# A change to a kernel

A Trainium2 kernel in raw Bass for eight cores. Each change is traced through the code before it is run; then its result is given, and at the end why.

## The inputs

From the reference program:

~~~python
D_MODEL = 1024
BATCH = 8
SEQ = 4096
DEPTH = 1
CHUNK = 64
SUB = 16
N_SUB = CHUNK // SUB
HG_DK = 128
HG_HEADS = D_MODEL // HG_DK
HG_DV = D_MODEL // HG_HEADS
HG_WIDTH = HG_HEADS * HG_DK
HG_VWIDTH = HG_HEADS * HG_DV
CONV_WIDTH = D_MODEL
CONV_TAPS = 31
FFN_HIDDEN = -(-8 * D_MODEL // (3 * 256)) * 256
DEEPNORM_ALPHA = (2 * DEPTH) ** 0.25
DEEPNORM_BETA = (8 * DEPTH) ** -0.25
LN_EPS = 1e-5
IN_WIDTH = 2 * HG_WIDTH + 2 * HG_VWIDTH + 2 * CONV_WIDTH + 2 * D_MODEL
IN_SPLITS = [HG_WIDTH,
             2 * HG_WIDTH,
             2 * HG_WIDTH + HG_VWIDTH,
             2 * HG_WIDTH + 2 * HG_VWIDTH,
             2 * HG_WIDTH + 2 * HG_VWIDTH + CONV_WIDTH,
             2 * HG_WIDTH + 2 * HG_VWIDTH + 2 * CONV_WIDTH,
             2 * HG_WIDTH + 2 * HG_VWIDTH + 2 * CONV_WIDTH + D_MODEL]
kernel_name = "hgrn2_conformer_conv_gated_hybrid"
def setup_inputs(seed: int = 0) -> dict:
    key = jax.random.key(seed)
    ks = jax.random.split(key, 20)
    f32 = jnp.float32
    def nrm(k, shape, scale):
        return jax.random.normal(k, shape, f32) * scale
    return {
        "x": jax.random.normal(ks[0], (BATCH, SEQ, D_MODEL), f32),
        "w_in": nrm(ks[1], (DEPTH, D_MODEL, IN_WIDTH), D_MODEL ** -0.5),
        "lb_param": nrm(ks[2], (DEPTH + 1, HG_WIDTH), 0.1),
        "hg_norm_g": 1.0 + nrm(ks[3], (DEPTH, HG_DV), 0.01),
        "w_hg_out": nrm(ks[4], (DEPTH, HG_VWIDTH, D_MODEL), HG_VWIDTH ** -0.5),
        "conv_w": nrm(ks[5], (DEPTH, CONV_TAPS, CONV_WIDTH), CONV_TAPS ** -0.5),
        "conv_b": nrm(ks[6], (DEPTH, CONV_WIDTH), 0.01),
        "conv_ln_g": 1.0 + nrm(ks[7], (DEPTH, CONV_WIDTH), 0.01),
        "conv_ln_b": nrm(ks[8], (DEPTH, CONV_WIDTH), 0.01),
        "w_conv_out": nrm(ks[9], (DEPTH, CONV_WIDTH, D_MODEL), CONV_WIDTH ** -0.5),
        "w_out": nrm(ks[10], (DEPTH, D_MODEL, D_MODEL), D_MODEL ** -0.5 * DEEPNORM_BETA),
        "ln1_g": 1.0 + nrm(ks[11], (DEPTH, D_MODEL), 0.01),
        "ln1_b": nrm(ks[12], (DEPTH, D_MODEL), 0.01),
        "w_ffn_in": nrm(ks[13], (DEPTH, D_MODEL, 2 * FFN_HIDDEN), D_MODEL ** -0.5),
        "w_ffn_out": nrm(ks[14], (DEPTH, FFN_HIDDEN, D_MODEL), FFN_HIDDEN ** -0.5 * DEEPNORM_BETA),
        "ln2_g": 1.0 + nrm(ks[15], (DEPTH, D_MODEL), 0.01),
        "ln2_b": nrm(ks[16], (DEPTH, D_MODEL), 0.01),
    }
~~~

## The kernel

This version passes the check below. Parts that the changes do not touch are left out, as marked.

~~~python
import numpy as np
from contextlib import ExitStack
import concourse.bass as bass
import concourse.mybir as mybir
from concourse.bass_utils import run_bass_kernel_spmd
F32 = mybir.dt.float32
BF16 = mybir.dt.bfloat16
AF = mybir.ActivationFunctionType
ALU = mybir.AluOpType
D = 1024
NH = 8
FFN = 2816
NJJ = FFN // 128
TAPS = 31
IN_W = 8192
ALPHA = 2.0 ** 0.25
LN_EPS = 1e-5
RMS_EPS = LN_EPS * 128.0
N_CORES = 8
SEQ = 4096
TS = 512
NST = SEQ // TS
GRAN = 256
ACT_SETS = {AF.Tanh: "A", AF.Silu: "A", AF.Ln: "B", AF.Exp: "B", AF.Sigmoid: "C"}
XLAT = 0.40
ACT_PEN = 2.6
ACT_HOLD = 0.0
DMA_RATE = 220000.0
class Prog:
    ENGS = ("pe", "act", "dve", "pool", "sp")
    SAME_SYNC = ("act", "dve", "pool")
    def __init__(self):
        self.ops = []
        self.lastw = {}
        self.readers = {}
        self.dsem_count = {}
        self.dsem_last = {}
        self.epoch = 0
    def add(self, eng, fn, reads=(), writes=(), dsem=None, dur=0.3, lat=0.0, tbl=None, nbytes=0, after=()):
        i = len(self.ops)
        deps = set(after)
        for r in reads:
            w = self.lastw.get(r)
            if w is not None:
                deps.add(w)
        for w_ in writes:
            lw = self.lastw.get(w_)
            if lw is not None:
                deps.add(lw)
            deps.update(self.readers.get(w_, ()))
        for r in reads:
            self.readers.setdefault(r, []).append(i)
        for w_ in writes:
            self.lastw[w_] = i
            self.readers[w_] = []
        deps.discard(i)
        op = dict(eng=eng, fn=fn, deps=deps, dsem=dsem, sig=False, dval=None, ep=self.epoch,
                  dur=dur, lat=lat, tbl=tbl, nbytes=nbytes)
        if dsem is not None:
            if dsem in self.dsem_last:
                deps.add(self.dsem_last[dsem])
            self.dsem_last[dsem] = i
            self.dsem_count[dsem] = self.dsem_count.get(dsem, 0) + 16
            op["dval"] = self.dsem_count[dsem]
        self.ops.append(op)
        return i
    def list_schedule(self):
        ops = self.ops
        n = len(ops)
        body = [i for i in range(n) if ops[i]["fn"] is not None]
        tailops = [i for i in range(n) if ops[i]["fn"] is None]
        succ = [[] for _ in range(n)]
        indeg = [0] * n
        for i in body:
            for d in ops[i]["deps"]:
                succ[d].append(i)
                indeg[i] += 1
        blev = [0.0] * n
        for i in reversed(body):
            m = 0.0
            for j in succ[i]:
                if blev[j] > m:
                    m = blev[j]
            op = ops[i]
            blev[i] = m + op["dur"] + op["lat"] + op["nbytes"] / DMA_RATE
        ready_t = [0.0] * n
        finish = [0.0] * n
        eng_free = {e: 0.0 for e in self.ENGS}
        dma_free = 0.0
        cur_tbl = None
        ready = {e: [] for e in self.ENGS}
        for i in body:
            if indeg[i] == 0:
                ready[ops[i]["eng"]].append(i)
        order = []
        left = len(body)
        while left:
            best = None
            for e in self.ENGS:
                lst = ready[e]
                if not lst:
                    continue
                if e == "act":
                    t_e = max(eng_free[e], min([ready_t[i] + (
                        ACT_HOLD if ops[i]["tbl"] not in (None, cur_tbl) else 0.0) for i in lst]))
                else:
                    t_e = max(eng_free[e], min([ready_t[i] for i in lst]))
                if best is None or t_e < best[0]:
                    best = (t_e, e)
            t_e, e = best
            lst = ready[e]
            cands = [i for i in lst if ready_t[i] <= t_e + 1e-9]
            if e == "act":
                now = [i for i in cands if ops[i]["tbl"] in (None, cur_tbl)]
                cands = now or cands
                i = max(cands, key=lambda q: (blev[q] - (ACT_PEN if (ops[q]["tbl"] not in (None, cur_tbl)) else 0.0), -q))
            else:
                i = max(cands, key=lambda q: (blev[q], -q))
            lst.remove(i)
            op = ops[i]
            dur = op["dur"]
            if e == "act" and op["tbl"] is not None and op["tbl"] != cur_tbl:
                dur += 1.3
                cur_tbl = op["tbl"]
            eng_free[e] = t_e + dur
            if op["dsem"] is not None:
                dma_free = max(dma_free, t_e + dur) + op["nbytes"] / DMA_RATE
                finish[i] = dma_free + op["lat"]
            else:
                finish[i] = t_e + dur + op["lat"]
            order.append(i)
            left -= 1
            for j in succ[i]:
                indeg[j] -= 1
                lat = 0.0 if ops[j]["eng"] == e and op["dsem"] is None else XLAT
                if finish[i] + lat > ready_t[j]:
                    ready_t[j] = finish[i] + lat
                if indeg[j] == 0:
                    ready[ops[j]["eng"]].append(j)
        order += tailops
        remap = {old: new for new, old in enumerate(order)}
        newops = [ops[i] for i in order]
        for op in newops:
            op["deps"] = {remap[d] for d in op["deps"]}
        self.ops = newops
        self.est_makespan = max(finish) if finish else 0.0
    def finalize(self):
        ops = self.ops
        for op in ops:
            keep = set()
            latest = {}
            for d in op["deps"]:
                dop = ops[d]
                if dop["dsem"] is not None:
                    keep.add(d)
                elif dop["eng"] != op["eng"] or op["eng"] in self.SAME_SYNC:
                    if d > latest.get(dop["eng"], -1):
                        latest[dop["eng"]] = d
            for d in latest.values():
                ops[d]["sig"] = True
                keep.add(d)
            op["deps"] = keep
        cnt = {}
        for op in ops:
            if op["dsem"] is None and op["sig"]:
                k = (op["eng"], op["ep"])
                cnt[k] = cnt.get(k, 0) + 1
                op["sval"] = cnt[k]
        self.max_sval = max(cnt.values()) if cnt else 0
        waited = {e: {} for e in self.ENGS}
        for op in ops:
            need = {}
            for d in op["deps"]:
                dop = ops[d]
                if dop["dsem"] is not None:
# ... lines 176 to 182 left out
            for key, val in need.items():
                if val > w.get(key, 0):
                    w[key] = val
                    waits.append((key, val))
            op["waits"] = waits
    def emit(self, block, esems, dsems):
        handles = {"pe": block.tensor, "act": block.scalar, "dve": block.vector,
                   "pool": block.gpsimd, "sp": block.sync}
        for ename in self.ENGS:
# ... lines 192 to 194 left out
            def body(eng, myops=myops, ename=ename):
                for op in myops:
                    for (kind, k), val in op["waits"]:
                        eng.wait_ge(dsems[k] if kind == "d" else esems[k], val)
                    if op["fn"] is None:
                        continue
                    inst = op["fn"](eng)
                    if op["dsem"] is not None:
                        inst.then_inc(dsems[op["dsem"]], 16)
                    elif op["sig"]:
                        inst.then_inc(esems[(ename, op["ep"])], 1)
            handles[ename](body)
class V:
    def __init__(self, ap, k):
        self.ap = ap
        self.k = k
    def r(self, pat, **kw):
        return V(self.ap.rearrange(pat, **kw), self.k)
    def bc(self, axis, shape):
        return V(self.ap.unsqueeze(axis).broadcast_to(shape), self.k)
class Tl:
    def __init__(self, nc, name, base, off, shape, dt):
        assert off % GRAN == 0
        self.esz = 4 if dt == F32 else 2
        n = 1
        for s in shape:
            n *= s
        self.bytes = n * self.esz
        self.off = off
        self.h = nc.alloc_sbuf_tensor_at("sb_" + name, [128] + list(shape), dt, offset=base + off)
        self.idx = np.arange(n).reshape(shape)
        self.cache = {}
    def __getitem__(self, sl):
        if not isinstance(sl, tuple):
            sl = (sl,)
        tag = str(sl)
        if tag not in self.cache:
            e = (self.off + self.idx[sl].ravel() * self.esz) // GRAN
            self.cache[tag] = [("m", int(g)) for g in np.unique(e)]
        return V(self.h[(slice(None),) + sl], self.cache[tag])
    def all(self):
        return self[tuple(slice(None) for _ in self.idx.shape)]
def fsz(ap):
    n = 1
    for d in ap.shape[1:]:
        n *= d
    return n
NPP = 64
NCST = 128 + 4 + TS
def build_nc():
    nc = bass.Bass("TRN2", target_bir_lowering=False)
    def din(name, shape):
        return nc.dram_tensor(name, shape, F32, kind="ExternalInput").ap()
    x_d = din("x", [SEQ, D])
    xt_d = din("xt", [NST, 128, 8 * TS])
    w1_d = din("w1", [NH, 6, 128, 1024])
    tp_d = din("tp", [8, 4, 128, 2048])
    wm_d = din("wm", [8, 128, 4 * 1024])
    wo_d = din("w_out", [D, D])
    f1_d = din("wf1", [NJJ, 128, 2048])
    f2_d = din("w_ffn_out", [FFN, D])
    pp_d = din("pp", [128, NPP])
    lnp_d = din("lnp", [128, 4, D])
    cst_d = din("cst", [128, NCST])
    out_d = nc.dram_tensor("out", [SEQ, D], F32, kind="ExternalOutput").ap()
    yD = nc.dram_tensor("yD", [8, 128, SEQ], F32, kind="Internal").ap()
    onD = nc.dram_tensor("onD", [128, NH, SEQ], BF16, kind="Internal").ap()
    mxD = nc.dram_tensor("mxD", [NST, 128, 8, TS], BF16, kind="Internal").ap()
    f1D = nc.dram_tensor("f1D", [NJJ, 128, 2048], BF16, kind="Internal").ap()
    P = Prog()
    es = ExitStack()
    with es:
        base = (nc.sbuf_base + 255) // 256 * 256
        room = nc.sbuf_usable_end - base
        K = 1024
        def tile(name, off, shape, dt):
            t = Tl(nc, name, base, int(off), shape, dt)
            assert t.off + t.bytes <= room, (name, t.off + t.bytes, room)
            return t
        class Bump:
            def __init__(self, at, end):
                self.at, self.end = int(at), int(end)
            def __call__(self, name, shape, dt):
                t = tile(name, self.at, shape, dt)
                self.at += (t.bytes + GRAN - 1) // GRAN * GRAN
                assert self.at <= self.end, (name, self.at, self.end)
                return t
        top = room // GRAN * GRAN
        c = Bump(0, 7 * K)
        identB = c("identB", [128], BF16)
        ones128 = c("ones128", [128], BF16)
        ones1024 = c("ones1024", [128], BF16)
        cst = c("cst", [NCST], F32)
        pp = c("pp", [NPP], F32)
        lbt = c("lbt", [4, NH], F32)
        st6 = [c(f"st{i}", [12], F32) for i in range(2)]
        mvs = [c(f"mv{i}", [2], F32) for i in range(2)]
        lgs = [c(f"lg{i}", [1], F32) for i in range(2)]
        rss = [c(f"rs{i}", [1], F32) for i in range(2)]
        mask = cst[0:128]
        e_rms = cst[128:129]
        e_ln = cst[129:130]
        e_ln4 = cst[130:131]
        scanmask = cst[132:132 + TS]
        xT = tile("xT", 7 * K, [NST, 8, TS], BF16)
        b = Bump(71 * K, top)
        NW = 10
        Wr = [b(f"W{i}", [8, 128], BF16) for i in range(NW)]
        Tp = [b(f"Tp{i}", [8, 2, 128], BF16) for i in range(4)]
        U2 = b("U2", [129, 32], BF16)
        Y2 = b("Y2", [32, 128], F32)
        YT = [b(f"YT{i}", [1024], F32) for i in range(4)]
        conv_end = b.at
        F = [[b(f"F{i}_{p}", [TS], F32) for i in range(4)] for p in range(2)]
# ... lines 309 to 324 left out
        NY = 11
# ... lines 326 to 332 left out
        un = [b2(f"un{i}", [8, TS], BF16) for i in range(2)]
        on = b2("on", [8, TS], BF16)
        wj = [tile(f"wj{i}", 71 * K + i * 8 * K, [4, 8, 128], BF16) for i in range(2)]
        b2 = Bump(conv_end, top)
        wj += [b2(f"wj{i}", [4, 8, 128], BF16) for i in range(2, 8)]
        mix = [b2(f"mix{i}", [TS], BF16) for i in range(4)]
        sab = [[b2(f"sab{i}_{q}", [TS], F32) for q in range(2)] for i in range(2)]
        wout = tile("wout", 7 * K, [8, D], BF16)
        wf2 = tile("wf2", 23 * K, [NJJ, D], BF16)
        lnt = tile("lnt", 71 * K, [4, D], F32)
        R = [tile(f"R{i}", Tp[0].off + i * 4 * K, [D], F32) for i in range(4)]
        mxi = [tile(f"mxi{i}", Tp[0].off + 16 * K + i * 8 * K, [8, TS], BF16) for i in range(2)]
        NF = 6
        f1r = [tile(f"f1r{i}", Tp[0].off + 32 * K + i * 4 * K, [2, 8, 128], BF16) for i in range(NF)]
        b3 = Bump(conv_end, top)
        actb = b3("actb", [NJJ, TS], BF16)
        hT = [b3(f"hT{i}", [8, TS], BF16) for i in range(2)]
        R += [b3(f"R{i}", [D], F32) for i in range(4, 8)]
        hb = [b3(f"hb{i}", [D], BF16) for i in range(2)]
        sg3 = [tile(f"sg{i}", 67 * K + i * 2 * K, [TS], F32) for i in range(2)]
        sg3 += [tile(f"sg{i}", 83 * K + i * 2 * K, [TS], F32) for i in range(2, 4)]
        psb = [es.enter_context(nc.psum_tensor(f"psb{i}", [128, 512], F32)) for i in range(8)]
        NEP = 8
        esems = {(e, ep): es.enter_context(nc.semaphore(f"s_{e}_{ep}"))
                 for e in ("pe", "act", "dve", "pool") for ep in range(NEP)}
        block = es.enter_context(nc.Block())
        def ks(*vs):
            out = []
            for v in vs:
                out += v.k
            return out
        def mm(out, lhsT, rhs, start, stop):
            o, l, r = out.ap, lhsT.ap, rhs.ap
            return P.add("pe", lambda e: e.matmul(o, lhsT=l, rhs=r, start=start, stop=stop), ks(lhsT, rhs), out.k,
                         dur=max(60, fsz(r)) / 2400.0 + 0.003, lat=0.15)
        def tr(out, in_):
            o, i, d = out.ap, in_.ap, identB.all().ap
            P.add("pe", lambda e: e.transpose(o, i, d), ks(in_, identB.all()), out.k, dur=0.06, lat=0.15)
        def act(out, in_, func, scale=None, bias=None):
            kw = {}
            rd = list(in_.k)
            ptr = 0
            for nm, v in (("scale", scale), ("bias", bias)):
                if v is None:
                    continue
                if isinstance(v, V):
                    kw[nm] = v.ap
                    rd += v.k
                    ptr += 1
                else:
                    kw[nm] = v
            o, i = out.ap, in_.ap
            return P.add("act", lambda e: e.activation(out=o, in_=i, func=func, **kw), rd, out.k,
                         dur=0.19 + fsz(o) / 1200.0 + 0.09 * ptr, tbl=ACT_SETS.get(func))
        def edur(eng, n, rate):
            return 0.16 + n / 960.0 / rate if eng == "dve" else 0.2 + n * 2.2 / 1200.0
        def tt(out, a, b_, op, eng="dve", rate=1.0):
            o, x, y = out.ap, a.ap, b_.ap
            return P.add(eng, lambda e: e.tensor_tensor(out=o, in0=x, in1=y, op=op), ks(a, b_), out.k,
                         dur=edur(eng, fsz(o), rate))
        def ts(out, a, s1, s2, op0, op1, eng="dve", rate=1.4):
            rd = list(a.k)
            sc = []
            for s in (s1, s2):
                if isinstance(s, V):
                    rd += s.k
                    sc.append(s.ap)
                else:
                    sc.append(s)
            o, x = out.ap, a.ap
            return P.add(eng, lambda e: e.tensor_scalar(out=o, in0=x, scalar1=sc[0], scalar2=sc[1], op0=op0, op1=op1),
                         rd, out.k, dur=(edur(eng, fsz(o), rate) if eng == "dve" else 0.2 + fsz(o) * 1.2 / 1200.0))
        def stt(out, a, s, b_, op0, op1, after=()):
            rd = ks(a, b_)
            if isinstance(s, V):
                rd += s.k
                sv = s.ap
            else:
                sv = s
            o, x, y = out.ap, a.ap, b_.ap
            return P.add("dve", lambda e: e.scalar_tensor_tensor(out=o, in0=x, scalar=sv, in1=y, op0=op0, op1=op1),
                         rd, out.k, dur=0.19 + fsz(o) / 960.0, after=after)
        def cp(out, in_, eng="dve", rate=1.0):
            if eng == "act":
                return act(out, in_, AF.Copy)
            o, i = out.ap, in_.ap
            return P.add(eng, lambda e: e.tensor_copy(out=o, in_=i), in_.k, out.k,
                         dur=(edur(eng, fsz(o), rate) if eng == "dve" else 0.2 + fsz(o) * 1.2 / 1200.0))
        def memset(out, val, eng="dve"):
            o = out.ap
            return P.add(eng, lambda e: e.memset(o, val), [], out.k, dur=0.1 + fsz(o) / 960.0)
        def vtr(out, in_):
            o, i = out.ap, in_.ap
            return P.add("dve", lambda e: e.transpose(out=o, in_=i), in_.k, out.k, dur=0.16 + fsz(o) / 960.0)
        dnames = []
        def dma(eng, out, in_, reads, writes, dsem, nbytes, after=()):
            if dsem not in dnames:
                dnames.append(dsem)
            return P.add(eng, lambda e: e.dma_start(out=out, in_=in_), reads, writes, dsem=dsem,
                         dur=(0.9 if eng == "pool" else 0.08), lat=2.0, nbytes=nbytes, after=after)
        def load(t, src, dsem, nbytes, cast=False, reads=(), after=()):
            return dma("pool" if cast else "sp", t.ap, src, list(reads), t.k, dsem, nbytes, after)
        ps_free = list(range(8))
        def newps():
            assert ps_free, "out of PSUM banks"
            i = ps_free.pop(0)
            return i
        def relps(*ids):
            for i in ids:
                assert i not in ps_free
                ps_free.append(i)
        def pv(i, a=0, z=512):
            return V(psb[i][:, a:z], [("ps", i)])
        def pv3(i, n):
            return V(psb[i][:].rearrange("p (a b) -> p a b", a=n), [("ps", i)])
        ctr = {}
        def ring(lst, name):
            i = ctr.get(name, 0)
            ctr[name] = i + 1
            return lst[i % len(lst)], i % len(lst)
        load(cst.all(), cst_d, "c0", 128 * NCST * 4)
        load(pp.all(), pp_d, "c1", 128 * NPP * 4)
        def wload(h, q):
            t, i = ring(Wr, "W")
            load(t.all(), w1_d[h, q].rearrange("p (k n) -> p k n", k=8), f"w{i}", 128 * 4096, cast=True)
            return t
        Wh = {}
        def xload(t, pieces):
            n = 8 // pieces
            for i in range(pieces):
                src = xt_d[t].rearrange("p (k n) -> p k n", k=8)[:, i * n:(i + 1) * n, :]
                load(xT[t, i * n:(i + 1) * n, :], src, f"x{t}_{i}", 128 * n * TS * 4, cast=True)
        Wh[("h", 0)] = [wload(0, 0)]
        xload(0, 4)
        Wh[("h", 0)] += [wload(0, q) for q in (1, 2, 3)]
        Wh[("g", 0)] = [wload(0, q) for q in (4, 5)]
        for t in range(1, NST):
            xload(t, 1)
        one = sgl[0]
        memset(one[0:128], 1.0 / 128.0)
        cp(ones128.all(), one[0:128])
        memset(one[128:256], 1.0 / 1024.0)
        cp(ones1024.all(), one[128:256])
        idf = sgl[1]
        memset(idf.all(), 0.0)
        memset(U2[0, :], 0.0)
        memset(Tb[0][0, :], 0.0)
        from_cst = V(cst.h[:, 0:128], cst[0:128].k)
        up = one[256:384]
        cp(up, from_cst)
        tt(idf[1:128], V(cst.h[:, 1:128], mask.k), V(cst.h[:, 0:127], mask.k), ALU.subtract)
        cp(idf[0:1], V(cst.h[:, 0:1], mask.k))
        cp(identB.all(), idf[0:128])
        lb0, lb1 = pp[0:8], pp[8:16]
        gn = pp[16:17]
        tt(lbt[3, :], lb0, lb1, ALU.subtract)
        act(lbt[0, :], lbt[3, :], AF.Sigmoid)
        ts(lbt[1, :], lbt[0, :], -0.5, 0.5, ALU.mult, ALU.add)
        ts(lbt[2, :], lbt[0, :], 0.5, -0.5, ALU.mult, ALU.add)
        ts(lbt[3, :], lbt[0, :], 0.5, 0.5, ALU.mult, ALU.add)
        def cbv(j):
            return pp[24 + j:25 + j]
        def cgv(j):
            return pp[32 + j:33 + j]
        def cbbv(j):
            return pp[40 + j:41 + j]
        last_pe = [0]
        def front(s):
            h, t = divmod(s, 8)
            p = s % 2
            if t == 0 and ("h", h) not in Wh:
                Wh[("h", h)] = [wload(h, q) for q in range(4)]
            wq, wf, wo, wi = Wh[("h", h)]
            F0, F1, F2, F3 = F[p]
            for (w, dst, fn) in ((wf, F1, AF.Tanh), (wq, F0, AF.Silu), (wo, og[p], AF.Silu)):
# ... lines 508 to 629 left out
        def conv(j):
# ... lines 631 to 641 left out
            for q4 in range(4):
# ... lines 643 to 646 left out
                yield
        def merged(gens):
            gens = list(gens)
            while gens:
                for g in list(gens):
                    try:
                        next(g)
                    except StopIteration:
                        gens.remove(g)
                        continue
                    yield
        def run(gens):
            for _ in merged(gens):
                pass
        def chain(*gens):
            for g in gens:
                yield from g
        def cast_f1(i, after):
            dma("pool", f1D[i], f1_d[i], [], [("f1D", i)], f"cf{i % 4}", 128 * 12288, after=[after])
        def lnconv(t):
# ... lines 667 to 694 left out
        def wmload(j):
            load(wj[j].all(), wm_d[j].rearrange("p (s k n) -> p s k n", s=4, k=8), f"wm{j}", 128 * 16384, cast=True)
        def onload(t):
            load(on.all(), onD[:, :, t * TS:(t + 1) * TS], "onl", 128 * 8192, reads=[("onD", t, h) for h in range(8)])
        def merge_tile(t):
# ... lines 700 to 719 left out
        P.epoch = 0
# ... lines 721 to 724 left out
        for s in range(64):
# ... lines 726 to 731 left out
            while gk < want:
                gg.append(glu(gk))
                gk += 1
                if gk % 8 == 0:
                    gg.append(conv(gk // 8 - 1))
            if gg:
                gens.append(chain(*gg))
            if s == 57:
                gens.append(lnconv(0))
            if s >= 8 and s % 2 == 0 and ncast < NJJ:
                cast_f1(ncast, last_pe[0])
                ncast += 1
            run(gens)
            if s == 62:
                wmload(0)
                wmload(1)
        while ncast < NJJ:
            cast_f1(ncast, last_pe[0])
            ncast += 1
        onload(0)
        for j in range(2, 8):
            wmload(j)
        for t in range(NST):
            P.epoch = 4 if t < 4 else 5
            gens = [merge_tile(t)]
            if t + 1 < NST:
                gens.append(lnconv(t + 1))
            if t == 2:
                load(wout.all(), wo_d.rearrange("(k p) n -> p k n", p=128), "wo", 128 * 32768, cast=True)
            if t >= 3:
                a, z = 4 * t - 12, 4 * t - 8
                load(wf2[a:z, :], f2_d[a * 128:z * 128, :].rearrange("(k p) n -> p k n", p=128), f"f2_{t}",
                     128 * 4096 * (z - a), cast=True)
            run(gens)
            if t + 1 < NST:
                onload(t + 1)
        load(lnt.all(), lnp_d, "lnt", 128 * 16384)
        load(wf2[20:22, :], f2_d[20 * 128:22 * 128, :].rearrange("(k p) n -> p k n", p=128), "f2_8", 128 * 8192, cast=True)
        f1q = []
        def f1load(t, jj):
            tl, i = ring(f1r, "f1r")
            load(tl.all(), f1D[jj].rearrange("p (s k n) -> p s k n", s=2, k=8), f"f1_{i}", 128 * 4096, reads=[("f1D", jj)])
            return tl
        def rload(t):
            for tb in range(4):
                i = (t % 2) * 4 + tb
                load(R[i].all(), x_d[t * TS + tb * 128:t * TS + tb * 128 + 128, :], f"r{i}", 128 * 4096)
        def mxload(t):
            load(mxi[t % 2].all(), mxD[t], f"mi{t % 2}", 128 * 8192, reads=[("mxD", t, j) for j in range(8)])
        def lnorm(r, gi, eps, hbt=None):
            q = ctr.get("ln", 0)
            ctr["ln"] = q + 1
            q %= 2
            s6, mv, lg, rs = st6[q], mvs[q], lgs[q], rss[q]
            for hf in range(2):
                o, i = s6[hf * 6:hf * 6 + 6], r[hf * 512:hf * 512 + 512]
                P.add("dve", lambda e, o=o.ap, i=i.ap: e.bn_stats(out=o, in_=i), i.k, o.k, dur=0.68)
            P.add("dve", lambda e, o=mv.all().ap, i=s6.all().ap: e.bn_aggr(out=o, in_=i), s6.all().k, mv.all().k, dur=0.2)
            act(lg.all(), mv[1:2], AF.Ln, bias=eps)
            act(rs.all(), lg.all(), AF.Exp, scale=-0.5)
            yield
            ts(r.all(), r.all(), mv[0:1], rs.all(), ALU.subtract, ALU.mult)
            tt(r.all(), r.all(), lnt[gi, :], ALU.mult)
            tt(r.all(), r.all(), lnt[gi + 1, :], ALU.add)
            if hbt is not None:
                cp(hbt.all(), r.all(), eng="act")
            yield
        def pre(t):
            rload(t)
            mxload(t)
            yield
            for tb in range(4):
                r = R[(t % 2) * 4 + tb]
                for hf in range(2):
                    ps = newps()
                    for kc in range(8):
                        mm(pv(ps), mxi[t % 2][kc, tb * 128:tb * 128 + 128], wout[kc, hf * 512:hf * 512 + 512],
                           kc == 0, kc == 7)
                    rv = r[hf * 512:hf * 512 + 512]
                    stt(rv, rv, 2.0 * ALPHA, pv(ps), ALU.mult, ALU.add)
                    relps(ps)
                    yield
                h_, _ = ring(hb, "hb")
                yield from lnorm(r, 0, e_ln4, h_)
                ps = newps()
                psv = V(psb[ps][:].bitcast(BF16), [("ps", ps)])
                for kc in range(8):
                    tr(V(psv.ap[:, kc * 128:kc * 128 + 128], psv.k), h_[kc * 128:kc * 128 + 128])
                cp(hT[t % 2][:, tb * 128:tb * 128 + 128], V(psv.ap.rearrange("p (a b) -> p a b", a=8), psv.k),
                   eng=("act" if tb % 2 else "dve"))
                relps(ps)
                yield
        def ffn1(t):
            for jj in range(NJJ):
                w = f1load(t, jj)
                pg, pu = newps(), newps()
                for (ps, si) in ((pg, 0), (pu, 1)):
                    for kc in range(8):
                        mm(pv(ps), w[si, kc, :], hT[t % 2][kc, :], kc == 0, kc == 7)
                sg, _ = ring(sg3, "sg3")
                act(sg.all(), pv(pg), AF.Silu)
                tt(actb[jj, :], sg.all(), pv(pu), ALU.mult)
                relps(pg, pu)
                yield
        def ffn2(t):
            for tb in range(4):
                i = (t % 2) * 4 + tb
                r = R[i]
                for hf in range(2):
                    ps = newps()
                    for kc in range(NJJ):
                        mm(pv(ps), actb[kc, tb * 128:tb * 128 + 128], wf2[kc, hf * 512:hf * 512 + 512],
                           kc == 0, kc == NJJ - 1)
                        if kc % 8 == 7:
                            yield
                    rv = r[hf * 512:hf * 512 + 512]
                    stt(rv, rv, ALPHA, pv(ps), ALU.mult, ALU.add)
                    relps(ps)
                    yield
                yield from lnorm(r, 2, e_ln)
                row = t * TS + tb * 128
                dma("sp", out_d[row:row + 128, :], r.all().ap, r.all().k, [], f"o{i}", 128 * 4096)
        P.epoch = 6
        run([pre(0)])
        for t in range(NST):
            P.epoch = 6 if t < 4 else 7
            gens = [chain(ffn1(t), ffn2(t))]
            if t + 1 < NST:
                gens.append(pre(t + 1))
            run(gens)
        dsems = {d: es.enter_context(nc.semaphore("d_" + d)) for d in dnames}
        P.add("sp", None)
        fin = P.ops[-1]
        P.list_schedule()
        P.finalize()
        print("list schedule: estimated makespan %.0f us, %d ops, max count %d, %d dma semaphores" % (
            P.est_makespan, len(P.ops), P.max_sval, len(dnames)))
        fin["waits"] = [(("d", f"o{i}"), P.dsem_count[f"o{i}"]) for i in range(8)]
        P.emit(block, esems, dsems)
    return nc
def make_consts():
    cst = np.zeros((128, NCST), np.float32)
    p = np.arange(128)[:, None]
    t = np.arange(128)[None, :]
    cst[:, 0:128] = (p <= t).astype(np.float32)
    cst[:, 128] = RMS_EPS
    cst[:, 129] = LN_EPS
    cst[:, 130] = 4.0 * LN_EPS
    m = np.zeros(TS, np.float32)
    m[::64] = 1.0
    cst[:, 132:132 + TS] = m
    return cst
def pack_params(lb_param, hg_norm_g, conv_b, conv_ln_g, conv_ln_b):
    pp = np.zeros((128, NPP), np.float32)
    pp[:, 0:16] = lb_param.reshape(2, NH, 128).transpose(2, 0, 1).reshape(128, 16)
    pp[:, 16] = hg_norm_g.reshape(128)
    pp[:, 24:32] = conv_b.reshape(8, 128).T
    pp[:, 32:40] = conv_ln_g.reshape(8, 128).T
    pp[:, 40:48] = conv_ln_b.reshape(8, 128).T
    return pp
def toeplitz(conv_w):
    m = np.zeros((1024, 2, 32, 32), np.float32)
    for r in range(32):
        for q in range(32):
# ... lines 896 to 899 left out
    m = m.reshape(8, 4, 32, 2, 32, 32)
    out = np.zeros((8, 4, 32, 32, 2, 4, 32), np.float32)
    for g in range(4):
        out[:, g, :, :, :, g, :] = m[:, g].transpose(0, 3, 1, 2, 4)
    out = out.reshape(8, 128, 4, 8 * 2 * 128).transpose(0, 2, 1, 3)
    return np.ascontiguousarray(out)
def blocks(w):
    n = w.shape[1] // 128
    return np.ascontiguousarray(w.reshape(8, 128, n, 128).transpose(2, 1, 0, 3)).reshape(n, 128, 1024)
def make_in_maps(x, w_in, lb_param, hg_norm_g, w_hg_out, conv_w, conv_b, conv_ln_g, conv_ln_b,
                 w_conv_out, w_out, ln1_g, ln1_b, w_ffn_in, w_ffn_out, ln2_g, ln2_b):
    f = lambda a: np.ascontiguousarray(np.asarray(a, dtype=np.float32))
    lnp = np.ascontiguousarray(np.broadcast_to(
        np.stack([f(ln1_g)[0], f(ln1_b)[0], f(ln2_g)[0], f(ln2_b)[0]])[None], (128, 4, D)))
    wb = blocks(f(w_in)[0]).reshape(8, 8, 128, 1024)
    w1 = np.ascontiguousarray(np.stack([wb[0], wb[1], wb[3], wb[2], wb[4], wb[5]], axis=1))
    w1 = w1[:, [0, 1, 2, 3, 4, 5]]
    wm = np.stack([wb[6], wb[7], blocks(f(w_conv_out)[0]), blocks(f(w_hg_out)[0])], axis=2)
# ... lines 918 to 930 left out
        maps.append(dict(shared, x=xs[i], xt=np.ascontiguousarray(xt).reshape(NST, 128, 8 * TS)))
    return maps
def kernel(**inputs):
    in_maps = make_in_maps(**inputs)
    nc = build_nc()
    res = run_bass_kernel_spmd(nc, in_maps, core_ids=list(range(N_CORES)))
    return np.stack([np.asarray(r["out"], dtype=np.float32) for r in res.results], axis=0)
~~~

## The check

Each version is built for the chip and then run in the instruction-level simulator with its race detector on. The run must end, and the outputs must be finite and agree with the reference within bounds. A version can fail by a data race, a semaphore race, a deadlock, NaN or inf, wrong values, a read of memory that it has not written, or a refusal by the build. The simulator fills memory that was never written with NaN and refuses most reads of bytes that still belong to an earlier tile. The race detector takes semaphore waits and drains, with what follows from them, as order. Queue order serves between TensorE's matmuls and transposes, except in the row-tile case below; on another engine it does not order a compute instruction's write after an earlier compute instruction's read, whatever the distance. It also counts as data races, when nothing orders them, two engines on one PSUM bank and 32-partition quadrant, reads included; two matmuls from different row tiles of one tiling mode into one bank and quadrant; and two Pool instructions in which different Q7 cores both read or both write the same 16 partitions, the cores being counted from each operand's start partition. A wait on an engine's compute instruction covers its earlier compute instructions. Most reads of SBUF or PSUM bytes last written under another tensor's name are refused, padding included.

## Change 1, to the kernel above

~~~diff
--- before.py
+++ after.py
@@ -36,7 +36,7 @@
         self.dsem_count = {}
         self.dsem_last = {}
         self.epoch = 0
-    def add(self, eng, fn, reads=(), writes=(), dsem=None, dur=0.3, lat=0.0, tbl=None, nbytes=0, after=()):
+    def add(self, eng, fn, reads=(), writes=(), dsem=None, dur=0.3, lat=0.0, tbl=None, nbytes=0, after=(), behind=()):
         i = len(self.ops)
         deps = set(after)
         for r in reads:
@@ -54,7 +54,7 @@
             self.lastw[w_] = i
             self.readers[w_] = []
         deps.discard(i)
-        op = dict(eng=eng, fn=fn, deps=deps, dsem=dsem, sig=False, dval=None, ep=self.epoch,
+        op = dict(eng=eng, fn=fn, behind=set(behind), deps=deps, dsem=dsem, sig=False, dval=None, ep=self.epoch,
                   dur=dur, lat=lat, tbl=tbl, nbytes=nbytes)
         if dsem is not None:
             if dsem in self.dsem_last:
@@ -72,7 +72,7 @@
         succ = [[] for _ in range(n)]
         indeg = [0] * n
         for i in body:
-            for d in ops[i]["deps"]:
+            for d in ops[i]["deps"] | ops[i]["behind"]:
                 succ[d].append(i)
                 indeg[i] += 1
         blev = [0.0] * n
@@ -132,9 +132,11 @@
             left -= 1
             for j in succ[i]:
                 indeg[j] -= 1
-                lat = 0.0 if ops[j]["eng"] == e and op["dsem"] is None else XLAT
-                if finish[i] + lat > ready_t[j]:
-                    ready_t[j] = finish[i] + lat
+                if i not in ops[j]["deps"]:
+                    ready_t[j] = max(ready_t[j], eng_free[e])
+                else:
+                    lat = 0.0 if ops[j]["eng"] == e and op["dsem"] is None else XLAT
+                    ready_t[j] = max(ready_t[j], finish[i] + lat)
                 if indeg[j] == 0:
                     ready[ops[j]["eng"]].append(j)
         order += tailops
@@ -240,7 +242,7 @@
         n *= d
     return n
 NPP = 64
-NCST = 128 + 4 + TS
+NCST = 128 + 4
 def build_nc():
     nc = bass.Bass("TRN2", target_bir_lowering=False)
     def din(name, shape):
@@ -287,6 +289,7 @@
         cst = c("cst", [NCST], F32)
         pp = c("pp", [NPP], F32)
         lbt = c("lbt", [4, NH], F32)
+        scm = c("scm", [TS], F32)
         st6 = [c(f"st{i}", [12], F32) for i in range(2)]
         mvs = [c(f"mv{i}", [2], F32) for i in range(2)]
         lgs = [c(f"lg{i}", [1], F32) for i in range(2)]
@@ -295,7 +298,6 @@
         e_rms = cst[128:129]
         e_ln = cst[129:130]
         e_ln4 = cst[130:131]
-        scanmask = cst[132:132 + TS]
         xT = tile("xT", 7 * K, [NST, 8, TS], BF16)
         b = Bump(71 * K, top)
         NW = 10
@@ -348,9 +350,9 @@
         actb = b3("actb", [NJJ, TS], BF16)
         hT = [b3(f"hT{i}", [8, TS], BF16) for i in range(2)]
         R += [b3(f"R{i}", [D], F32) for i in range(4, 8)]
-        hb = [b3(f"hb{i}", [D], BF16) for i in range(2)]
+        hb = [tile(f"hb{i}", 87 * K + i * 2 * K, [D], BF16) for i in range(2)]
         sg3 = [tile(f"sg{i}", 67 * K + i * 2 * K, [TS], F32) for i in range(2)]
-        sg3 += [tile(f"sg{i}", 83 * K + i * 2 * K, [TS], F32) for i in range(2, 4)]
+        sg3 += [b3(f"sg{i}", [TS], F32) for i in range(2, 4)]
         psb = [es.enter_context(nc.psum_tensor(f"psb{i}", [128, 512], F32)) for i in range(8)]
         NEP = 8
         esems = {(e, ep): es.enter_context(nc.semaphore(f"s_{e}_{ep}"))
@@ -361,10 +363,10 @@
             for v in vs:
                 out += v.k
             return out
-        def mm(out, lhsT, rhs, start, stop):
+        def mm(out, lhsT, rhs, start, stop, behind=()):
             o, l, r = out.ap, lhsT.ap, rhs.ap
             return P.add("pe", lambda e: e.matmul(o, lhsT=l, rhs=r, start=start, stop=stop), ks(lhsT, rhs), out.k,
-                         dur=max(60, fsz(r)) / 2400.0 + 0.003, lat=0.15)
+                         dur=max(60, fsz(r)) / 2400.0 + 0.003, lat=0.15, behind=behind)
         def tr(out, in_):
             o, i, d = out.ap, in_.ap, identB.all().ap
             P.add("pe", lambda e: e.transpose(o, i, d), ks(in_, identB.all()), out.k, dur=0.06, lat=0.15)
@@ -425,11 +427,17 @@
             o, i = out.ap, in_.ap
             return P.add("dve", lambda e: e.transpose(out=o, in_=i), in_.k, out.k, dur=0.16 + fsz(o) / 960.0)
         dnames = []
+        row = {"on": True}
         def dma(eng, out, in_, reads, writes, dsem, nbytes, after=()):
             if dsem not in dnames:
                 dnames.append(dsem)
+            i = dma_add(eng, out, in_, reads, writes, dsem, nbytes, after, [row[eng]] if eng in row else [])
+            if row["on"]:
+                row[eng] = i
+            return i
+        def dma_add(eng, out, in_, reads, writes, dsem, nbytes, after, behind):
             return P.add(eng, lambda e: e.dma_start(out=out, in_=in_), reads, writes, dsem=dsem,
-                         dur=(0.9 if eng == "pool" else 0.08), lat=2.0, nbytes=nbytes, after=after)
+                         dur=(0.9 if eng == "pool" else 0.08), lat=2.0, nbytes=nbytes, after=after, behind=behind)
         def load(t, src, dsem, nbytes, cast=False, reads=(), after=()):
             return dma("pool" if cast else "sp", t.ap, src, list(reads), t.k, dsem, nbytes, after)
         ps_free = list(range(8))
@@ -450,8 +458,6 @@
             i = ctr.get(name, 0)
             ctr[name] = i + 1
             return lst[i % len(lst)], i % len(lst)
-        load(cst.all(), cst_d, "c0", 128 * NCST * 4)
-        load(pp.all(), pp_d, "c1", 128 * NPP * 4)
         def wload(h, q):
             t, i = ring(Wr, "W")
             load(t.all(), w1_d[h, q].rearrange("p (k n) -> p k n", k=8), f"w{i}", 128 * 4096, cast=True)
@@ -462,12 +468,21 @@
             for i in range(pieces):
                 src = xt_d[t].rearrange("p (k n) -> p k n", k=8)[:, i * n:(i + 1) * n, :]
                 load(xT[t, i * n:(i + 1) * n, :], src, f"x{t}_{i}", 128 * n * TS * 4, cast=True)
-        Wh[("h", 0)] = [wload(0, 0)]
+        wf0, _ = ring(Wr, "W")
+        load(YT[0].all(), w1_d[0, 1], "yt0", 128 * 4096)
+        load(pp.all(), pp_d, "c1", 128 * NPP * 4)
+        load(cst.all(), cst_d, "c0", 128 * NCST * 4)
         xload(0, 4)
-        Wh[("h", 0)] += [wload(0, q) for q in (1, 2, 3)]
-        Wh[("g", 0)] = [wload(0, q) for q in (4, 5)]
+        wq0, wo0, wi0 = [wload(0, q) for q in (0, 2, 3)]
+        Wh[("h", 0)] = [wq0, wf0, wo0, wi0]
+        Wh[("g", 0)] = [wload(0, q) for q in (5, 4)][::-1]
         for t in range(1, NST):
             xload(t, 1)
+        row["on"] = False
+        cp(wf0.all().r("p k n -> p (k n)"), YT[0].all(), rate=1.6)
+        memset(scm.all(), 0.0)
+        memset(V(scm.h[:, 0:TS:64], scm.all().k), 1.0)
+        scanmask = scm.all()
         one = sgl[0]
         memset(one[0:128], 1.0 / 128.0)
         cp(ones128.all(), one[0:128])
@@ -762,9 +777,10 @@
                 a, z = 4 * t - 12, 4 * t - 8
                 load(wf2[a:z, :], f2_d[a * 128:z * 128, :].rearrange("(k p) n -> p k n", p=128), f"f2_{t}",
                      128 * 4096 * (z - a), cast=True)
+            if t == NST - 1:
+                break
             run(gens)
-            if t + 1 < NST:
-                onload(t + 1)
+            onload(t + 1)
         load(lnt.all(), lnp_d, "lnt", 128 * 16384)
         load(wf2[20:22, :], f2_d[20 * 128:22 * 128, :].rearrange("(k p) n -> p k n", p=128), "f2_8", 128 * 8192, cast=True)
         f1q = []
@@ -796,6 +812,8 @@
             if hbt is not None:
                 cp(hbt.all(), r.all(), eng="act")
             yield
+        last_pre = [0]
+        last_ffn = [0]
         def pre(t):
             rload(t)
             mxload(t)
@@ -805,8 +823,9 @@
                 for hf in range(2):
                     ps = newps()
                     for kc in range(8):
-                        mm(pv(ps), mxi[t % 2][kc, tb * 128:tb * 128 + 128], wout[kc, hf * 512:hf * 512 + 512],
-                           kc == 0, kc == 7)
+                        last_pre[0] = mm(pv(ps), mxi[t % 2][kc, tb * 128:tb * 128 + 128],
+                                         wout[kc, hf * 512:hf * 512 + 512], kc == 0, kc == 7,
+                                         [last_pre[0]] if kc == 0 and last_pre[0] and t == 0 else [])
                     rv = r[hf * 512:hf * 512 + 512]
                     stt(rv, rv, 2.0 * ALPHA, pv(ps), ALU.mult, ALU.add)
                     relps(ps)
@@ -840,8 +859,9 @@
                 for hf in range(2):
                     ps = newps()
                     for kc in range(NJJ):
-                        mm(pv(ps), actb[kc, tb * 128:tb * 128 + 128], wf2[kc, hf * 512:hf * 512 + 512],
-                           kc == 0, kc == NJJ - 1)
+                        last_ffn[0] = mm(pv(ps), actb[kc, tb * 128:tb * 128 + 128], wf2[kc, hf * 512:hf * 512 + 512],
+                                         kc == 0, kc == NJJ - 1,
+                                         [last_ffn[0]] if kc == 0 and last_ffn[0] and t == NST - 1 else [])
                         if kc % 8 == 7:
                             yield
                     rv = r[hf * 512:hf * 512 + 512]
@@ -851,8 +871,12 @@
                 yield from lnorm(r, 2, e_ln)
                 row = t * TS + tb * 128
                 dma("sp", out_d[row:row + 128, :], r.all().ap, r.all().k, [], f"o{i}", 128 * 4096)
+        def late(n, g):
+            for _ in range(n):
+                yield
+            yield from g
+        run(gens + [late(13, pre(0))])
         P.epoch = 6
-        run([pre(0)])
         for t in range(NST):
             P.epoch = 6 if t < 4 else 7
             gens = [chain(ffn1(t), ffn2(t))]
@@ -877,9 +901,6 @@
     cst[:, 128] = RMS_EPS
     cst[:, 129] = LN_EPS
     cst[:, 130] = 4.0 * LN_EPS
-    m = np.zeros(TS, np.float32)
-    m[::64] = 1.0
-    cst[:, 132:132 + TS] = m
     return cst
 def pack_params(lb_param, hg_norm_g, conv_b, conv_ln_g, conv_ln_b):
     pp = np.zeros((128, NPP), np.float32)
~~~

### Trace

1. The hunks in order.
- `add` takes `behind` and stores it in the op.
- `list_schedule` uses `deps | behind` as edges; a behind-only edge adds no latency.
- `NCST` drops from 644 to 132. `scm` [512] fp32 is new in bump `c`, and `scanmask` over `cst` goes.
- `hb` moves to 87K and 89K; `sg2` and `sg3` move into `b3`.
- `mm` takes `behind`. `dma` chains each engine's first DMAs through `row`.
- The start is reordered: weight (0,1) loads to `YT[0]` in fp32 and DVE copies it to `W0`. `scm` is filled by memsets.
- The merge loop breaks at t = 7 before `run(gens)`, and `run(gens + [late(13, pre(0))])` stands after the `lnt` and `wf2[20:22]` loads.
- `pre` and `ffn2` matmul groups get `behind` edges. `make_consts` drops the mask.

2. Scheduler edges. Could `behind` form a cycle or a lost wait? Each `behind` entry is an index returned by an earlier `P.add`, so edges run forward in program order. `indeg` is counted over the same union from which `succ` is filled, so each edge is decremented once. `finalize` reads only `deps`, which are remapped; `behind` is not remapped but is not read after ordering. A behind edge joins ops of one engine (`row[eng]`, or PE to PE), and it produces no waits. No deadlock arises here.

3. Space in `c`. Each tile rounds to 256 bytes. Before: 3×256 + 2816 (`cst`, 2576 bytes) + 256 (`pp`) + 256 (`lbt`) + 8×256 = 6144. After: 768 + 768 (`cst`, 528 bytes) + 256 + 256 + 2048 (`scm`) + 2048 = 6144. The limit is 7168, so it fits.

4. New mask. `memset(scm.all(), 0.0)` writes all 512 columns, then `V(scm.h[:, 0:TS:64], scm.all().k)` sets columns 0, 64, ..., 448 to 1. The keys match, so the second memset depends on the first, and "dve" is in `SAME_SYNC`, giving a wait. `scanmask = scm.all()` is bound before `front` is called. The values equal the old `m[::64] = 1.0`.

5. First weights. `wf0` takes ring slot 0; `wload` for q = 0, 2, 3 takes slots 1, 2, 3. The list `[wq0, wf0, wo0, wi0]` matches `wq, wf, wo, wi = Wh[...]`. The gate pair loads q = 5 then 4 and is reversed to [4, 5]. `YT[0]` is 1024 fp32, which equals `w1_d[0, 1]` of [128, 1024], with no cast on "sp". The DVE copy turns it to bf16 in SBUF, which is legal for that engine, and it reads `YT[0]` keys written by that load. Later `conv` writes to `YT[0]` take a dependency through `readers`. Where could `row` mislead? It is a dictionary captured by `dma`; the local `row` of `ffn2` does not shadow it there. This place is sound.

6. `hb` and `sg3`. `Wr` spans 71K to 91K, so 87K to 91K is W8 and W9, dead after the first phase. `lnt` ends at 71K + 16K = 87K, so `hb` clears it. `Tp[0]` begins at 91K, where `R[0]` begins. The `b3` sum is unchanged: 4 KiB out, 4 KiB in. `hb` is written by `cp(hbt.all(), ...)` before `tr` reads it.

7. The merge tail, with what is program order. `add` resolves dependencies at the moment it is called. At t = 7 `gens = [merge_tile(7)]` only creates a generator, since `run` drives it with `next`. Next come the `wf2[16:20]` load, the break, and then these two calls:
`load(lnt.all(), lnp_d, "lnt", 128 * 16384)`
`load(wf2[20:22, :], ...)`.
Only afterwards does `run(gens + [late(13, pre(0))])` add the ops of tile 7. In the old text `run(gens)` for t = 7 ran before both loads.

8. Do these loads hit live bytes? `wj[0]` is at 71K to 79K and `wj[1]` at 79K to 87K (`71 * K + i * 8 * K`, 4×8×128×2 = 8 KiB). `lnt` is [4, 1024] fp32, 16 KiB, at 71K to 87K. It covers both completely. `wmload(0)` and `wmload(1)` are called once, after s = 62, and no printed line reloads them, while tiles 0 to 7 all run after that. The body of `merge_tile` is partly left out, but `wj` holds the eight blocks of merge weights loaded once for all eight tiles, and nothing printed gives tile 7 another source.

9. Is there a second live range? `xT` is [8, 8, 512] bf16 from 7K, 8 KiB per tile, so `xT[7]` is 63K to 71K. `wf2` row k is at 23K + 2K·k; rows 20 and 21 are 63K to 67K, the first half of `xT[7]`. The `wm` pack contains `wb[6], wb[7]`, input projection blocks that multiply x, so tile 7 needs `xT[7]`. At t = 3 the rows 0:4 cover 23K to 31K = `xT[2]`, already spent, and at t = 7 rows 16:20 cover 55K to 63K = `xT[6]`, also spent. Only rows 20:22 are premature.

10. Could the schedule rescue the order? Granule keys for 71K..87K have `lastw` = the `lnt` load when tile 7's matmuls are added, so they carry a dependency on that load and wait for it. The load waits for the tile 6 reads through `readers`. Thus on every schedule tile 7 reads `wj[0]` and `wj[1]` after `lnt` has landed. No race exists between these accesses, since the tracker orders them. The delay of 13 steps in `late` postpones `pre(0)` only, not the load.

11. What the read meets: bytes at 71K last written under the name `sb_lnt`, read as `sb_wj0`. The check refuses most reads of bytes last written under another tensor's name. The same holds for `xT[7, 0:4]` under `sb_wf2`. Without that refusal the last 512 rows would come out wrong.

12. Remaining places. `pre(0)` beside tile 7: `R[0..3]` at 91K to 107K and `mxi[0]` at 107K to 115K are tracked; `mxD[0]` was written by tile 0; `wout` was loaded at t = 2. PSUM use of `merge_tile` is in left-out lines, so whether `newps` runs dry with one extra bank cannot be read. The `behind` edges in `ffn2` at t = 7 point to earlier matmuls and are harmless.

13. Weighing. The certain fault on every schedule is the overwrite of `wj[0]`, `wj[1]` and half of `xT[7]` before tile 7 is traced. It is ordered by waits, so it is neither a race nor a hang, and the refusal on the stale name comes before any output comparison. Wrong values rank second, a build assertion on PSUM banks third. The forecast is a refused read in merge tile 7.

Verdict before the run: it reads memory that it has not written, or goes out of bounds (chance of passing: 4 in 100).

### Result

The version read memory that it had not written, or went out of bounds.

~~~text
RuntimeError: Attempt to read data for sbuf tensor sb_wj0_142 (id: 105) accessed memory that's potentially conflicting with
  - sb_lnt_160 (line 226, 
~~~

## Trying a fix

Steps 7 to 10 found this fault: `sb_wj0_142` (id 105) is `wj[0]`, and `sb_lnt_160` is `lnt`, to which line 226 of the cut message belongs. Both loads, `wf2[20:22]` included, must follow tile 7's trace, yet `lnt` must precede its first reader in `pre(0)`.

~~~diff
--- before.py
+++ after.py
@@ -782,6 +782,4 @@
             run(gens)
             onload(t + 1)
-        load(lnt.all(), lnp_d, "lnt", 128 * 16384)
-        load(wf2[20:22, :], f2_d[20 * 128:22 * 128, :].rearrange("(k p) n -> p k n", p=128), "f2_8", 128 * 8192, cast=True)
         f1q = []
         def f1load(t, jj):
@@ -872,10 +870,16 @@
                 row = t * TS + tb * 128
                 dma("sp", out_d[row:row + 128, :], r.all().ap, r.all().k, [], f"o{i}", 128 * 4096)
-        def late(n, g):
+        def late(n, m, g):
             for _ in range(n):
                 yield
-            yield from g
-        run(gens + [late(13, pre(0))])
+            for _ in range(m):
+                next(g)
+                yield
+        pre0 = pre(0)
+        run(gens + [late(13, 4, pre0)])
+        load(lnt.all(), lnp_d, "lnt", 128 * 16384)
+        load(wf2[20:22, :], f2_d[20 * 128:22 * 128, :].rearrange("(k p) n -> p k n", p=128), "f2_8", 128 * 8192, cast=True)
         P.epoch = 6
+        run([pre0])
         for t in range(NST):
             P.epoch = 6 if t < 4 else 7
~~~

Tile 7 is traced whole before `lnt` and `wf2[20:22]` load. Four steps of `pre(0)` still run beside it and stop before its first `lnt` read; its `hT[0]` writes, over `wj[4]` and `wj[5]`, also come afterwards. Left-out lines hold the remaining risks: `R[0..3]` or `mxi[0]` may overlap live `un` or `on` bytes, and PSUM banks may run out. The tiles printed before `un` likely keep it clear, so a pass is favoured. Chance of passing: 82 in 100.

The patched version passed the check.

The run confirms that the reported read is gone; it was not run on a chip. The patch cures the fault and gives up recording `pre(0)` beside tile 7 past its fourth step. No run tested moving `wf2[20:22]` alone. "Both loads [...] must follow tile 7's trace" asks too much: `lnt` need only follow the reads of `wj[0]` and `wj[1]`. "The tiles printed before `un`" are in left-out lines; that was a guess.

## Why change 1 failed

Dependencies follow the order of `P.add` calls: a load recorded before a generator's ops becomes the last writer of the bytes they read. The rule is in the kernel's own tracker; the refusal comes from the checker. In the starting kernel `run(gens)` for t = 7 preceded both loads. A chip would be harmed: by the code, tile 7 would multiply by layer-norm parameters.

The trace in hindsight. The trace's forecast was right, by the reported cause. Steps 7, 8 and 10 decided it.

Step 12 is incomplete: it lists `R[0..3]` and `mxi[0]` but omits `hT[0]`, which `pre(0)` also writes. It starts 22 KiB above `conv_end`, so it lies on `wj[4]` and `wj[5]`. Whether `pre(0)` would have overwritten them before tile 7's reads depends on left-out lines and was not run; the patched version records those writes after tile 7.

The effect of `wf2[20:22]` on `xT[7, 0:4]` was not run by itself: the failing run stopped at `wj[0]`, and the patched version moves both loads. Steps 8, 9 and 12 lean on left-out `merge_tile` lines. The result confirms the `wj[0]` read. It also closes the PSUM bank doubt for the failing version: `newps` asserts while `build_nc` records the ops, and that version got as far as a read in the simulator. The patched version records no more of `pre(0)` beside tile 7, and `pre` holds no bank across a `yield`, so that result had already answered the try's "PSUM banks may run out".

To carry over. When a change delays running a generator whose body records the ops, list every load or other write now recorded before it and compare their byte ranges with the buffers the generator still reads. Do the same for each buffer written by a generator newly merged beside it.
